# A small early write on the Activation DMA queue into the first output rows, and its ordering against the first store, in a rotary-embedding kernel

A Trainium2 kernel in Tile, reviewed for correctness before it was run.

## The reference

~~~python
import numpy as np
def setup_inputs():
    batch, seq_len, num_heads, head_dim = (8, 2048, 16, 64)
    return {'x': np.random.randn(batch, seq_len, num_heads, head_dim).astype(np.float32), 'cos': np.random.randn(seq_len, head_dim // 2).astype(np.float32), 'sin': np.random.randn(seq_len, head_dim // 2).astype(np.float32)}
def reference(x: np.ndarray, cos: np.ndarray, sin: np.ndarray) -> np.ndarray:
    head_dim = x.shape[-1]
    x1 = x[..., :head_dim // 2].copy()
    x2 = x[..., head_dim // 2:].copy()
    cos = cos[None, :, None, :].copy()
    sin = sin[None, :, None, :].copy()
    out1 = x1 * cos - x2 * sin
    out2 = x1 * sin + x2 * cos
    return np.concatenate([out1, out2], axis=-1).astype(np.float32)
import numpy as _np_drawn
_drawn = setup_inputs
def setup_inputs():
    _np_drawn.random.seed(165775339)
    return _drawn()
~~~

## The kernel before

This version passed the check below.

~~~python
from contextlib import ExitStack
import concourse.bass as bass
import concourse.tile as tile
from concourse import bass_utils, mybir
from concourse._compat import with_exitstack
@with_exitstack
def kernel_body(
    ctx: ExitStack,
    tc: tile.TileContext,
    x: bass.AP,
    cos: bass.AP,
    sin: bass.AP,
    out: bass.AP,
):
    nc = tc.nc
    f16 = mybir.dt.float16
    f32 = mybir.dt.float32
    B, S, H, D = x.shape
    Dh = D // 2
    P = nc.NUM_PARTITIONS
    J = S // P
    NBUF = 5
    const_pool = ctx.enter_context(tc.tile_pool(name="rope_const", bufs=1))
    io_pool = ctx.enter_context(tc.tile_pool(name="rope_io", bufs=NBUF))
    tmp_pool = ctx.enter_context(tc.tile_pool(name="rope_tmp", bufs=1))
    JA = 2
    head = const_pool.tile([P, JA, H, D], f32)
    x0 = x[0].rearrange("(p j) h d -> p j (h d)", j=J)
    sin_f = const_pool.tile([P, J, Dh], f32)
    cos_f = const_pool.tile([P, J, Dh], f32)
    cos_h = const_pool.tile([P, J, Dh], f16)
    sin_h = const_pool.tile([P, J, D], f16)
    nc.sync.dma_start(out=sin_f, in_=sin.rearrange("(p j) d -> p j d", j=J))
    nc.sync.dma_start(
        out=head.rearrange("p j h d -> p (j h d)"),
        in_=x0[:, 0:JA, :].rearrange("p j f -> p (j f)"),
    )
    nc.sync.dma_start(out=cos_f, in_=cos.rearrange("(p j) d -> p j d", j=J))
    loads = []
    def load(b):
        xt = io_pool.tile([P, J, H, D], f16)
        j0 = JA if b == 0 else 0
        dma = nc.gpsimd.dma_start(
            out=xt[:, j0:J, :, :].rearrange("p j h d -> p (j h d)"),
            in_=x[b].rearrange("(p j) h d -> p j (h d)", j=J)[:, j0:J, :].rearrange("p j f -> p (j f)"),
        )
        loads.append(dma)
        return xt
    def store(b, xt, j0=0):
        return nc.gpsimd.dma_start(
            out=out[b].rearrange("(p j) h d -> p j (h d)", j=J)[:, j0:J, :].rearrange("p j f -> p (j f)"),
            in_=xt[:, j0:J, :, :].rearrange("p j h d -> p (j h d)"),
        )
    def rotate(xt, j0, j1):
        v = tmp_pool.tile([P, J, H, D], f16)
        n = j1 - j0
        js = slice(j0, j1)
        shape = [P, n, H, 2, Dh]
        sin_b = sin_h[:, js, :].rearrange("p j (e d) -> p j e d", e=2).unsqueeze(2).to_broadcast(shape)
        cos_b = cos_h[:, js, :].unsqueeze(2).to_broadcast([P, n, 2 * H, Dh])
        xe = xt[:, js, :, :].rearrange("p j h (e d) -> p j h e d", e=2)
        nc.vector.tensor_mul(
            out=v[:, js, :, :].rearrange("p j h (e d) -> p j h e d", e=2),
            in0=xe[:, :, :, ::-1, :],
            in1=sin_b,
        )
        xw = xt[:, js, :, :].rearrange("p j h (e d) -> p j (h e) d", d=Dh)
        nc.vector.tensor_mul(out=xw, in0=xw, in1=cos_b)
        xa = xt[:, js, :, :].rearrange("p j h d -> p (j h d)")
        nc.vector.tensor_add(out=xa, in0=xa, in1=v[:, js, :, :].rearrange("p j h d -> p (j h d)"))
    tiles = [load(b) for b in range(NBUF - 1)]
    nc.scalar.copy(
        out=tiles[0][:, 0:JA, :, :].rearrange("p j h d -> p (j h d)"),
        in_=head.rearrange("p j h d -> p (j h d)"),
    )
    nc.scalar.copy(out=sin_h[:, :, Dh:D], in_=sin_f)
    nc.scalar.mul(out=sin_h[:, :, 0:Dh], in_=sin_f, mul=-1.0)
    nc.scalar.copy(out=cos_h, in_=cos_f)
    rotate(tiles[0], 0, JA)
    def part(b, j0, j1):
        return (
            out[b].rearrange("(p j) h d -> p j (h d)", j=J)[:, j0:j1, :].rearrange("p j f -> p (j f)"),
            tiles[b][:, j0:j1, :, :].rearrange("p j h d -> p (j h d)"),
        )
    def store_rows(b, j0, j1):
        dst, src = part(b, j0, j1)
        return nc.gpsimd.dma_start(out=dst, in_=src)
    first = store_rows(0, 0, 1)
    tc.add_manual_dep(
        first.ins,
        loads[NBUF - 2].ins.name,
        mybir.DependencyInfo(mybir.DependencyClass.NoSync, mybir.DependencyReason.DATA),
        reason="order of the ring",
    )
    tiles.append(load(NBUF - 1))
    tc.add_manual_dep(
        loads[NBUF - 1].ins,
        first.ins.name,
        mybir.DependencyInfo(mybir.DependencyClass.NoSync, mybir.DependencyReason.DATA),
        reason="order of the ring",
    )
    for b in range(B):
        rotate(tiles[b], JA if b == 0 else 0, J)
        if b < B - 1:
            st = store(b, tiles[b], 1 if b == 0 else 0)
            if b == 0:
                tc.add_manual_dep(
                    st.ins,
                    first.ins.name,
                    mybir.DependencyInfo(mybir.DependencyClass.NoSync, mybir.DependencyReason.DATA),
                    reason="order of the ring",
                )
        if b + NBUF < B:
            tiles.append(load(b + NBUF))
    dst, src = part(B - 1, 0, 9)
    gate = nc.gpsimd.dma_start(out=dst, in_=src)
    dst, src = part(B - 1, 9, J - JA)
    rest = nc.gpsimd.dma_start(out=dst, in_=src)
    tc.add_manual_dep(
        rest.ins,
        gate.ins.name,
        mybir.DependencyInfo(mybir.DependencyClass.NoSync, mybir.DependencyReason.DATA),
        reason="order of the ring",
    )
    dst, src = part(B - 1, J - JA, J)
    nc.scalar.copy(out=head.rearrange("p j h d -> p (j h d)"), in_=src)
    end = nc.sync.dma_start(out=dst, in_=head.rearrange("p j h d -> p (j h d)"))
    tc.add_manual_dep(
        end.ins,
        gate.ins.name,
        mybir.DependencyInfo(mybir.DependencyClass.Sync, mybir.DependencyReason.DATA),
        reason="the last rows go out behind this part",
    )
_INS = ['x', 'cos', 'sin']
_OUTS = [((8, 2048, 16, 64), 'float32')]
def kernel(**inputs):
    import numpy as _np
    import concourse.bacc as _bacc
    import concourse.tile as _tile
    from concourse import mybir as _mybir
    from concourse.bass_utils import run_bass_kernel_spmd as _run
    nc = _bacc.Bacc("TRN2", target_bir_lowering=False, num_devices=1)
    arrays, args = {}, []
    for name in _INS:
        a = _np.ascontiguousarray(inputs[name])
        if a.dtype.kind in "iu":
            a = a.astype(_np.int64)
        arrays[f"in_{name}_dram"] = a
        args.append(nc.dram_tensor(f"in_{name}_dram", a.shape, _mybir.dt.from_np(a.dtype), kind="ExternalInput").ap())
    for i, (shape, dtype) in enumerate(_OUTS):
        dt = _mybir.dt.from_np(_np.dtype(dtype))
        args.append(nc.dram_tensor(f"out_{i}_dram", shape, dt, kind="ExternalOutput").ap())
    with _tile.TileContext(nc) as tc:
        kernel_body(tc, *args)
    r = _run(nc, [arrays], core_ids=[0])
    got = tuple(r.results[0][f"out_{i}_dram"] for i in range(len(_OUTS)))
    return got[0]
~~~

## The change

The kernel applies rotary embedding in fp16 tiles, with casting loads and stores on the gpsimd queue and a short head part that lets the first store leave early. The change issues one tiny DMA from the Activation queue at the very start, so that output traffic opens before any result is ready. It writes a constant zero into the first element of row 0 of each partition in batch 0. A synchronising dependency makes the first real store follow it, so that the results replace the zeros.

~~~diff
--- before.py
+++ after.py
@@ -35,8 +35,12 @@
         out=head.rearrange("p j h d -> p (j h d)"),
         in_=x0[:, 0:JA, :].rearrange("p j f -> p (j f)"),
     )
     nc.sync.dma_start(out=cos_f, in_=cos.rearrange("(p j) d -> p j d", j=J))
+    opening = nc.scalar.dma_start(
+        out=out[0].rearrange("(p j) h d -> p j (h d)", j=J)[:, 0, 0:1],
+        in_=nc.const_aps.tensor(0.0, [P, 1], f32),
+    )
     loads = []
     def load(b):
         xt = io_pool.tile([P, J, H, D], f16)
         j0 = JA if b == 0 else 0
@@ -90,8 +94,14 @@
         first.ins,
         loads[NBUF - 2].ins.name,
         mybir.DependencyInfo(mybir.DependencyClass.NoSync, mybir.DependencyReason.DATA),
         reason="order of the ring",
+    )
+    tc.add_manual_dep(
+        first.ins,
+        opening.ins.name,
+        mybir.DependencyInfo(mybir.DependencyClass.Sync, mybir.DependencyReason.DATA),
+        reason="the result replaces the zeros",
     )
     tiles.append(load(NBUF - 1))
     tc.add_manual_dep(
         loads[NBUF - 1].ins,
~~~

## The check

The check is the build for the chip, then a run in the instruction-level simulator with its race detector on. The run must end, and the outputs must be finite and agree with the reference within bounds. The ways it can end:

A. it passes
B. a data race: two accesses to the same memory (SBUF, PSUM or DRAM) that nothing orders, a PSUM bank conflict among them
C. a semaphore race: a wait that different increments can meet, or an increment or clear that is not ordered with a wait and can change what the wait sees
D. deadlock or hang: instructions wait on each other for ever, whether the build finds the cycle, the simulator stops, or the run times out
E. NaN or inf turns up in an output or on the way
F. wrong values: finite, but they differ from the reference by more than the check allows
G. a read of memory that was never written or still holds another tile's data, or an access out of bounds
H. the build refuses the kernel: no space, an operand or instruction that the hardware rules do not allow, or a check of the builder such as low-precision accumulation
I. the chip stops the program with an error

## The review, before the run

**Write after write in `out[0]`.** This is the main risk.
- `J = 2048 // 128 = 16`, so in the view `"(p j) h d -> p j (h d)"` partition p starts at element p·16·1024 of the batch. `[:, 0, 0:1]` names 128 single elements, 16384 apart.
- `first = store_rows(0, 0, 1)` writes `[:, 0:1, :]`, which is 1024 elements from each of the same starts. Every zero is therefore overwritten.
- Nothing else touches those bytes. The rest of batch 0 goes out with `store(b, tiles[b], 1 if b == 0 else 0)`, which starts at j = 1. Other batches lie elsewhere.
- If `first` landed before `opening`, 128 outputs would be zero. Without an edge the detector would report two unordered writes.

**What orders them.**
- `opening` is on the Activation queue and `first` on gpsimd, so no queue order helps. The Trainium skill, "DMA: Bandwidth & Descriptors", says only the completion semaphore orders such transfers.
- The new edge is `tc.add_manual_dep(first.ins, opening.ins.name, ... DependencyClass.Sync ...)`. Its class is Sync, not the NoSync of the ring-order edges, so a wait is generated.
- Its direction is right: the dependent comes first and the predecessor's name second. `rest.ins, gate.ins.name` and `end.ins, gate.ins.name` read the same way.
- The previous version already used a Sync edge between DMAs on different queues (`end` behind `gate`) and built.
- `st` carries a NoSync edge behind `first`, so it is issued on gpsimd after the wait as well. Its bytes are disjoint from `opening` anyway.

**Source of the zeros.**
- `nc.const_aps.tensor(0.0, [P, 1], f32)` is a builder constant in SBUF, not a pool tile, so Tile has no slot or release for it.
- Its fill must precede the body. Engines read the same constants as operands, so the builder has to order the fill before their first instruction. A DMA issued from the Activation queue inherits that order.
- This is the place that deserves the least trust, because no line in the kernel shows the ordering.

**Shape, dtype, build rules.**
- Both sides are `[128, 1]` in f32, so there is no cast, and HWDGE on scalar is allowed.
- The outer dimension is 128 on both sides, so the transfer uses 16 engines with few descriptors. Four-byte runs are slow but legal.
- A builder check for a non-contiguous last dimension could object to a one-element run, but the slice `0:1` keeps step 1 and count 1.

**Deadlock.**
- `opening` waits for nothing in the body and precedes the Activation copies.
- On gpsimd the order is loads 0 to 3, `first`, then load 4. `first` waits on the DVE add and on `opening`. Neither depends on a later gpsimd instruction.
- Load 4 takes the fifth of `NBUF = 5` slots and needs no release. Load 5 waits for the batch 0 stores, all earlier in the ring. The counts are unchanged.

**Semaphores.** HWDGE transfers go from four (sin, head, cos, end) to five, against eight hardware DMA processors. Tile generates every increment and wait. A DMA with two waits already existed: `end` needs the scalar copy and `gate`.

**Unchanged parts.**
- `head` is reused at the end by `nc.scalar.copy(out=head..., in_=src)`. That copy is a tracked tile write after the early reads.
- The single `v` buffer is used only on DVE, and Tile adds the waits for its reuse.
- `xt` row ranges are disjoint between the head copy and load 0.
- The fp16 numerics are identical to the passing version.
- There is no matmul and no PSUM.

**Uninitialised reads.** `out` is only written. The constant is the only new read.

Chances: A 0.81, B 0.07, C 0.01, D 0.02, E 0.005, F 0.015, G 0.01, H 0.055, I 0.005.

Forecast: A

## The result

The version was refused by the build.

~~~text
ValueError: Your last dimension for out_0_dram ap.ap=[[16384, 128]] isn't contiguous! This results in O(n) DMAs for 1 element each. Fix or silence with `dma_start(..., allow_slow_non_contiguous=True)` or `with nc.allow_non_contiguous_dma(reason=...)`, which add [1, 1] padding
  line 164, in kernel: kernel_body(tc, *args)
  line 39, in kernel_body: opening = nc.scalar.dma_start(
~~~

## The repair

A later version passed the same check. Against the failing version:

~~~diff
--- before.py
+++ after.py
@@ -39,6 +39,7 @@
     opening = nc.scalar.dma_start(
         out=out[0].rearrange("(p j) h d -> p j (h d)", j=J)[:, 0, 0:1],
         in_=nc.const_aps.tensor(0.0, [P, 1], f32),
+        allow_slow_non_contiguous=True,
     )
     loads = []
     def load(b):
~~~

## Why

**The fault.** The new DMA writes one element per partition:

`out=out[0].rearrange("(p j) h d -> p j (h d)", j=J)[:, 0, 0:1],`

With `J = 16`, `H = 16` and `D = 64`, one step of `p` covers 16 · 16 · 64 = 16384 elements. The index `0` removes the `j` dimension. The slice `0:1` leaves a run of one element.

The tool prints the destination as `ap.ap=[[16384, 128]]`, that is step 16384 and count 128. The one-element dimension is no longer in the pattern. The last dimension is therefore the partition stride, and it is not contiguous.

Here `dma_start` refused this pattern, because it results in "O(n) DMAs for 1 element each". Here n is 128. The trace goes from `kernel_body(tc, *args)` to `opening = nc.scalar.dma_start(`, so the build stopped while it was tracing that call. The `tc.add_manual_dep` with reason "the result replaces the zeros" comes later in the code and was never reached.

The other DMAs do not meet this check. Each ends in a run of many adjacent elements: at least 32 for `cos` and `sin`, and at least 1024 for the row parts of `x` and `out`.

**The repair.** One line removes the refusal:

`allow_slow_non_contiguous=True,`

It is one of the two ways that the message offers to "Fix or silence". By the message, these add `[1, 1]` padding, which puts a one-element last dimension back into the pattern. The bytes addressed stay the same: 128 single f32 elements, 16384 apart. The flag thus accepts the slow form on purpose. It silences the check and does not make the access contiguous. For one transfer of 128 elements there is little to cure.

Nothing else changed between the two versions. The constant source, the choice of the Activation queue, the Sync edge from `opening` to `first` and the ring edges are all as in the failing version. Since the repaired version passed with the race detector on, none of them was a fault under this check.

Another way would be a longer contiguous run in the destination. A wider slice such as `0:2`, with a contiguous source of the same width, would give the pattern a real unit-step last dimension. `first` would still overwrite it, because it covers all 1024 elements of those rows (not run).

**Not settled.** The output does not show whether the slice or `dma_start` dropped the one-element dimension. It also does not show whether the transfer brings the speed it was added for.

## On a chip

In what is shown, only the builder objects: the repaired version sends the same 128 elements and passed in the simulator, though no run on a chip is shown. By the Trainium skill, "DMA: Bandwidth & Descriptors", a non-contiguous last dimension lowers to one descriptor per element, which costs speed; 128 of them are far below its limit of 65,535 per engine, above which such a DMA never completes.

## The review in hindsight

The review found the right check and then dismissed it: "A builder check for a non-contiguous last dimension could object to a one-element run, but the slice `0:1` keeps step 1 and count 1." It assumed that a dimension of count 1 is still in the pattern when the check runs. Nothing in the code supports that.

Its own earlier line had the evidence: the view "names 128 single elements, 16384 apart". A pattern whose only dimension with more than one element steps by 16384 has no contiguous run to offer. "Four-byte runs are slow but legal" treated a slow form as one the builder accepts.

The fact that the version before had built proved nothing here, because none of its DMAs moves single elements. `opening` was the first of its kind, and so deserved more than 0.055 for H.

The least trust went to the order of the constant's fill. The repaired version passed with that source unchanged. The reasoning on the overwrite, on the Sync edge and on the absence of a cycle also held: those lines are the same in the version that passed.

## What to carry to other kernels

When a change adds a DMA of one element per row, write out the DRAM pattern without its dimensions of count 1 and look at the step of the last one that remains. If it is not 1, this builder can refuse the call, as it did here with a builder constant as the source, unless it carries `allow_slow_non_contiguous=True` or stands inside `nc.allow_non_contiguous_dma(reason=...)`. A slice such as `0:1` is no proof of a contiguous last dimension. Earlier DMAs that built with long runs say nothing about a new one without them.
